# One transformer layer: mixed attention branches, output projection and squared-ReLU MLP

A Trainium2 kernel in Tile, and a series of changes to it. Each change is traced through the code, then its result is given.

The kernel normalises x, projects it with split weights (an F32R high part and a low remainder, three matmuls per product), runs three kinds of attention unit (`Nsa`, `Sb`, `Dil`), then the output projection and the MLP. Two Python streams are interleaved on a modelled `clock`: the attention units, and a `filler` generator that traces projections and later the MLP. Delayed callbacks in `pending` trace transposes and stores, and keys in `done` tell a unit when its operands in `q_d`, `k_d`, `v_d` or `nq_d` may be loaded. Heads live in 11 SBUF slots counted by `live`; weights pass through `wraw`, `whi` and `wlo` slots. Semaphores follow the traced order of reads and writes, so what the Python code must get right is that order and the slot demand.

## The inputs

The reference program's inputs, by name, type and shape:

~~~text
x: float32 [1, 1024, 1024]
norm_mix: float32 [1, 1024]
norm_mlp: float32 [1, 1024]
w_in: float32 [1, 1024, 2956]
qk_gain_nsa: float32 [1, 4, 64]
qk_gain_dil: float32 [1, 2, 64]
cmp_pe: float32 [1, 2, 32, 64]
cmp_w1: float32 [1, 2, 2048, 128]
cmp_w2: float32 [1, 2, 128, 64]
w_out: float32 [1, 768, 1024]
w_up: float32 [1, 1024, 4096]
w_down: float32 [1, 4096, 1024]
~~~

## The kernel

This version passes the check below. Parts that the changes do not touch are left out, as marked.

~~~python
from contextlib import ExitStack
import numpy as np
import concourse.bass as bass
import concourse.tile as tile
from concourse import mybir
from concourse._compat import with_exitstack
from concourse.masks import make_identity
F32 = mybir.dt.float32
F32R = mybir.dt.float32r
AF = mybir.ActivationFunctionType
OP = mybir.AluOpType
AX = mybir.AxisListType.X
S, D, HD, DFF = 1024, 1024, 64, 4096
NB = S // 128
EPS = 1e-6
WMAX = 268
SLOPES = [float(v) for v in np.exp2(-8.0 * np.arange(1, 11, dtype=np.float32) / np.float32(10)).astype(np.float32)]
A, B = slice(0, 64), slice(64, 128)
DIL_PAIRS = [((1, 0), (2, 0)), ((0, 0), (0, 1)), ((1, 1), (2, 1))]
def _w_in_groups():
    kv, gate, dil, sb = 256, 640, 652, 1804
    r = lambda c, n=64: list(range(c, c + n))
# ... lines 23 to 33 left out
W_GROUPS = _w_in_groups()
W_OFF = {}
# ... lines 36 to 40 left out
def tile_trunk(ctx, tc, x, xT, w_in, w_out, w_up, w_down, cw1, cw2, small, t_nsa, t_dil, out):
    nc = tc.nc
    PS = bass.MemoryType.PSUM
    consts = ctx.enter_context(tc.tile_pool(name="consts", bufs=1))
    stat = ctx.enter_context(tc.tile_pool(name="stat", bufs=6))
    psum = ctx.enter_context(tc.tile_pool(name="psum", bufs=1, space=PS))
    dram = ctx.enter_context(tc.tile_pool(name="dram", bufs=1, space=bass.MemoryType.DRAM))
    def ps_dense():
        return psum.tile([128, 512], F32, tag="dense", bufs=2, name="pd")
    def ps_s():
        return psum.tile([128, 512], F32, tag="s", bufs=3, name="pscore")
    def ps_tp():
        return psum.tile([128, 512], F32, tag="tp", bufs=2, name="ptp")
    def ps_o():
        return psum.tile([128, 512], F32, tag="o", bufs=1, name="po")
    cat_d = dram.tile([768, S], F32, name="cat_d")
    xch = dram.tile([2, 2, 2, 512, 2], F32, name="xch")
    q_d, k_d, v_d = [dram.tile([6, 2, 128, S], F32, name=n) for n in ("q_d", "k_d", "v_d")]
    kl_d = dram.tile([6, 128, S], F32, name="kl_d")
    nq_d = dram.tile([4, 128, 512], F32, name="nq_d")
    q_r, k_r, v_r, kl_r = [t.bitcast(F32R) for t in (q_d, k_d, v_d, kl_d)]
    sm_t = consts.tile([128, 53], F32, name="sm_t")
    gains, g1, g2, peT = sm_t[:, 0:5], sm_t[:, 5:13], sm_t[:, 13:21], sm_t[:, 21:53]
    ident = consts.tile([128, 128], F32, name="ident")
    mhalf = consts.tile([128, 1], F32, name="mhalf")
    qg = consts.tile([128, 13], F32, name="qg")
    gates = consts.tile([128, NB, 12], F32, name="gates")
    rs = consts.tile([128, 6, NB], F32, name="rs")
    r_n, e_n, nr_n, e_p, r2 = rs[:, 0], rs[:, 1], rs[:, 2], rs[:, 3], rs[:, 4]
    kc_d = consts.tile([128, 64], F32R, name="kc_d")
    kc_l = consts.tile([64, 64], F32R, name="kc_l")
    v_c = consts.tile([64, 128], F32R, name="v_c")
    def put_hi(dst, src, g=None):
        if g is None:
            nc.scalar.copy(dst, src)
        else:
            nc.scalar.activation(dst, src, AF.Copy, scale=g)
    def put(dst_hi, dst_lo, src, g=None, pool=False):
        put_hi(dst_hi, src, g)
        if g is None:
            eng = nc.gpsimd if pool else nc.vector
            eng.tensor_tensor(dst_lo, src, dst_hi.bitcast(F32), op=OP.subtract)
        else:
            nc.vector.scalar_tensor_tensor(dst_lo, src, g, dst_hi.bitcast(F32), op0=OP.mult, op1=OP.subtract)
    actx = ExitStack()
    hctx = ExitStack()
    slots = actx.enter_context(tc.tile_pool(name="slots", bufs=11))
    ckp = actx.enter_context(tc.tile_pool(name="ck", bufs=10))
    ptp = actx.enter_context(tc.tile_pool(name="pT", bufs=3))
    tabs = actx.enter_context(tc.tile_pool(name="tabs", bufs=1))
    hpool = hctx.enter_context(tc.tile_pool(name="hT", bufs=1, side="right"))
    wpool = hctx.enter_context(tc.tile_pool(name="wpool", bufs=3, side="right"))
    stg = hctx.enter_context(tc.tile_pool(name="stg", bufs=6, side="right"))
    hT_hi = hpool.tile([128, 8, S], F32R, name="hT_hi")
    hT_lo = hpool.tile([128, 8, S], F32R, name="hT_lo")
    r_bc = hpool.tile([128, S], F32, name="r_bc")
    def slot(name, dt=F32R):
        return slots.tile([128, S], dt, tag="slot", name=name)
    def ck(name, dt=F32):
        return ckp.tile([128, 2 * WMAX], dt, tag="ck", name=name)
    def sg_t(name, dt=F32):
        return stg.tile([128, 2 * WMAX], dt, tag="stg", name=name)
    def load_w(key):
        if key[0] == 'w1':
            n, pieces, src, o0 = 128, 2, cw1[key[1]], 0
        else:
            n = len(W_GROUPS[key])
            pieces, src, o0 = 1 if n == 128 else 2, w_in, W_OFF[key]
        res = []
        for i in range(pieces):
            k = 8 if key[0] == 'w1' else 8 // pieces
            o = o0 + i * k * n
            hi = wpool.tile([128, 4 * WMAX], F32R, tag="whi", name="whi")
            lo = wpool.tile([128, 4 * WMAX], F32R, tag="wlo", name="wlo")
            m = k * n // 2
            for c in (0, m):
                raw = wpool.tile([128, 2 * WMAX], F32, tag="wraw", bufs=WRAW, name="wraw")[:, :m]
                nc.sync.dma_start(raw, src[:, o + c:o + c + m])
                put(hi[:, c:c + m], lo[:, c:c + m], raw, pool=True)
            res.append(tuple(t[:, :k * n].rearrange("p (k c) -> p k c", c=n) for t in (hi, lo)))
        return res
    def w_at(W, d, total=8):
        hi, lo = W[d * len(W) // total]
        return hi[:, d % (total // len(W))], lo[:, d % (total // len(W))]
    def by_residue(t):
        return t.rearrange("p (j u r) -> p j r u", j=2, r=4)
    def tokens(t, d, tb, perm):
        if not perm:
            return t[:, d, 128 * tb:128 * tb + 128]
        return by_residue(t[:, d])[:, tb // 4, tb % 4]
    clock = [0.0]
    pending = []
    WRAW = 2
    FLIP, START, END = 1.6, 5.0, 2.5
    SLOTS = 11
    live = [4]
    blocked = [False]
    class At:
        def __init__(self, t):
            self.t = t
    def take(n):
        while live[0] + n > SLOTS:
            blocked[0] = True
            yield None
        blocked[0] = False
        live[0] += n
    def free(n):
        live[0] -= n
    def later(delay, f):
        pending.append((clock[0] + delay, f))
    def run_due(all_=False):
        while pending and (all_ or pending[0][0] <= clock[0]):
            pending.pop(0)[1]()
    def tick(cost):
        clock[0] += cost
        run_due()
    def proj_tok(W, n, tb, perm):
        ps = ps_dense()
        for d in range(8):
            whi, wlo = w_at(W, d)
            for j, (a, b) in enumerate(((hT_hi, whi), (hT_hi, wlo), (hT_lo, whi))):
                nc.tensor.matmul(ps[:, :n], tokens(a, d, tb, perm), b,
                                 start=(d == 0 and j == 0), stop=(d == 7 and j == 2))
            yield 0.00128 * n
        return ps
    def proj_T_step(ps, W, half, d):
        cs = slice(512 * half, 512 * half + 512)
        whi, wlo = w_at(W, d)
        for j, (a, b) in enumerate(((whi, hT_hi), (wlo, hT_hi), (whi, hT_lo))):
            nc.tensor.matmul(ps, a, b[:, d, cs], start=(d == 0 and j == 0), stop=(d == 7 and j == 2))
    def proj_T(W, half):
        ps = ps_dense()
        for d in range(8):
            proj_T_step(ps, W, half, d)
            yield 0.65
        return ps
    def normed_blocks(W, n, nh, tb0, e_t, perm=False, scaled=0):
# ... lines 178 to 184 left out
        ss = stat.tile([128, 2, 4], F32, tag="hss", bufs=3, name="hss")
        s = ss[:, :, :nh]
        nc.vector.tensor_reduce(s, sv.rearrange("p t (h d) -> p t h d", d=64), axis=AX, op=OP.add)
        nc.vector.scalar_tensor_tensor(s, s, 1.0 / HD, e_t[:, tb0:tb0 + 2].unsqueeze(2).to_broadcast([128, 2, nh]),
                                       op0=OP.mult, op1=OP.add)
        nc.gpsimd.tensor_tensor(s, s, mhalf.unsqueeze(2).to_broadcast([128, 2, nh]), op=OP.pow)
        if scaled:
# ... lines 192 to 198 left out
    def pair_T(v2, c0):
        tp = ps_tp()
        for i in range(4):
            nc.tensor.transpose(tp[:, 128 * i:128 * i + 128], v2[i // 2][:, i % 2, c0:c0 + 128], ident)
        return tp
    w_ahead, w_keys = [], [('sbq', 0), ('sbk', 0), ('sbv', 0), ('sbq', 1), ('sbk', 1), 'kvc', ('sbv', 1), ('w1', 0),
                           ('dv', 0), ('w1', 1), ('dqk', 0), ('dqk', 1), ('dv', 1), ('dqk', 2), ('dv', 2),
                           ('sbq', 2), ('sbk', 2), ('sbv', 2), 'kv', 'q']
    def fetch_w():
        w_ahead.append(load_w(w_keys.pop(0)))
    def next_w():
        while w_keys and len(w_ahead) < 2:
            fetch_w()
        return w_ahead.pop(0)
    nc.sync.dma_start(sm_t, small)
    fetch_w()
    make_identity(nc, ident)
    ident_r, ahead = [consts.tile([128, 128], F32R, name=n) for n in ("ident_r", "ahead")]
    nc.scalar.copy(ident_r, ident)
    msk = hpool.tile([128, 128], F32, tag="diag", bufs=2, name="msk")
    nc.gpsimd.memset(msk, 0.0)
    nc.gpsimd.affine_select(out=msk, in_=msk, pattern=[[-1, 128]], base=0, channel_multiplier=1,
                            compare_op=OP.is_gt, fill=-1e30)
    nc.scalar.copy(ahead, msk)
    nc.vector.memset(mhalf, -0.5)
    ones = hpool.tile([128, 128], F32, name="ones")
    nc.vector.memset(ones, 1.0)
    pqk = [ps_dense(), ps_dense()], [ps_s(), ps_s()]
    Wqk = [w_ahead.pop(0)]
    for d in range(8):
        xr = slot("xr", F32)
        nc.sync.dma_start(xr, xT[128 * d:128 * d + 128])
        put(hT_hi[:, d], hT_lo[:, d], xr, g1[:, d:d + 1])
        if d == 0:
            Wqk.append(load_w(w_keys.pop(0)))
        for W, pp in zip(Wqk, pqk):
            for half in range(2):
                proj_T_step(pp[half], W, half, d)
        clock[0] += 2.6
        if d == 5:
            fetch_w()
    raw0 = [slot("raw0", F32) for _ in range(3)]
    ebc = slot("ebc", F32)
    for t, pp in zip(raw0, pqk):
        for half in range(2):
            nc.scalar.copy(t[:, 512 * half:512 * half + 512], pp[half])
    for tb in range(NB):
        xr = slot("xs", F32)
        nc.gpsimd.dma_start(xr, x[128 * tb:128 * tb + 128])
        nc.scalar.activation(ebc, xr, AF.Square, accum_out=r_n[:, tb:tb + 1])
    nc.vector.tensor_scalar(r_n, r_n, 1.0 / D, EPS, op0=OP.mult, op1=OP.add)
    nc.vector.tensor_scalar(e_n, r_n, EPS, None, op0=OP.mult)
    nc.gpsimd.tensor_tensor(r_n, r_n, mhalf.to_broadcast([128, NB]), op=OP.pow)
    nc.vector.tensor_scalar(nr_n, r_n, -1.0, None, op0=OP.mult)
    def spread(col, dst, q):
        tp = ps_tp()
        for i in range(4):
            dg = hpool.tile([128, 128], F32, tag="diag", bufs=2, name="diag")
            nc.vector.tensor_scalar(dg, ident, col[:, 4 * q + i:4 * q + i + 1], None, op0=OP.mult)
            nc.tensor.matmul(tp[:, 128 * i:128 * i + 128], ones, dg, start=True, stop=True)
        nc.scalar.copy(dst[:, 512 * q:512 * q + 512], tp)
    def spread_all():
        for q in range(2):
            spread(r_n, r_bc, q)
            spread(e_n, ebc, q)
    def residue_order():
        tp = ps_tp()
        for b in range(NB):
            nc.tensor.transpose(tp[:, b:b + 1], by_residue(ebc[0:1])[:, b // 4, b % 4], ident[0:1, 0:1])
        nc.vector.tensor_copy(e_p, tp[:, 0:NB])
    for h in range(10):
        src = gains[:, 0:1] if h < 4 else gains[:, 2:3]
        sl = SLOPES[6 + h] if h < 4 else SLOPES[h - 4] * (1 if h < 6 else 4)
        nc.vector.tensor_scalar(qg[:, h:h + 1], src, 0.125 / sl, None, op0=OP.mult)
    for p, pair in enumerate(DIL_PAIRS):
        for r, u in zip((A, B), pair):
            i = 4 + 2 * u[0] + u[1]
            nc.vector.tensor_copy(qg[r, 10 + p:11 + p], qg[r, i:i + 1])
    nsa = {}
    def nsa_kv(W_kv):
        yield from take(6)
        ks_d, kw_d, ks_l, kw_l, v_s, v_w = [slot(n) for n in ("ks_d", "kw_d", "ks_l", "kw_l", "v_s", "v_w")]
        nsa['sel'], nsa['win'] = (ks_d, ks_l[A], v_s), (kw_d, kw_l[A], v_w)
        for half in range(2):
            v2 = []
            for tb0 in (4 * half, 4 * half + 2):
                v = yield from normed_blocks(W_kv, 268, 2, tb0, e_n, scaled=2)
                v2.append(v)
                ts = slice(tb0, tb0 + 2)
                for vt, c in ((v_s, 128), (v_w, 192)):
                    w = vt.rearrange("p (t c) -> p t c", t=8)[:, ts]
                    put(w[:, :, 0:64], w[:, :, 64:128], v[:, :, c:c + 64])
                for i in range(2):
                    nc.scalar.activation(gates[:, tb0 + i], v[:, i, 256:268], AF.Exp, scale=nr_n[:, tb0 + i:tb0 + i + 1])
                nc.vector.tensor_scalar(gates[:, ts], gates[:, ts], 1.0, None, op0=OP.add)
                nc.vector.reciprocal(gates[:, ts], gates[:, ts])
            def fin(half=half, v2=v2):
                cs = slice(512 * half, 512 * half + 512)
                tp = pair_T(v2, 0)
                for r, kd, kl in ((A, ks_d, ks_l), (B, kw_d, kw_l)):
                    put(kd[A, cs], kl[A, cs], tp[r], gains[r, 1:2])
                    put_hi(kd[B, cs], tp[r], gains[r, 1:2])
            later(6.0, fin)
    def nsa_q(W_q, half):
        v2 = []
        for i in range(2):
            v2.append((yield from normed_blocks(W_q, 256, 4, 4 * half + 2 * i, e_n)))
        if half == 0:
            yield from take(2)
        def fin(p):
            tp = pair_T(v2, 128 * p)
            if half == 0:
                t = nsa['q', 0, p] = slot("nq").rearrange("p (h t) -> p h t", h=2)
                t = [t[:, 0], t[:, 1]]
            else:
                t = [sg_t("tnq", F32R)[:, :512] for _ in range(2)]
            for i, r in ((0, A), (1, B)):
                put(t[i][A], t[i][B], tp[r], qg[r, 2 * p + i:2 * p + i + 1])
                if half == 1:
                    nc.sync.dma_start(nq_d[2 * p + i], t[i].bitcast(F32))
        for p in range(2):
            later(6.0, lambda p=p: fin(p))
    def compress(c, rawT, W):
        yield from take(3)
        R = slot("R", F32)
# ... lines 324 to 336 left out
    def hidden(c, Rs, W):
# ... lines 338 to 341 left out
        for l in range(16):
            R = Rs[l // 8][:, :, 64 * (l % 8):64 * (l % 8) + 64]
# ... lines 344 to 380 left out
    def fin2(kx):
        tp = ps_tp()
        nc.tensor.transpose(tp[:64, :64], kx, ident[:64, :64])
        put(kc_d[A], kc_l, tp[:64, :64], gains[A, 4:5])
        put_hi(kc_d[B], tp[:64, :64], gains[A, 4:5])
        later(4.0, lambda: done.add('cmp'))
    ntab = tabs.tile([128, 1217], F32, name="ntab")
    nc.sync.dma_start(ntab, t_nsa)
    dtab = tabs.tile([128, 512], F32, name="dtab")
    nc.sync.dma_start(dtab, t_dil)
    t_sel, t_edge, t_cmp, vm = ntab[:, 0:S], ntab[:, S:S + 128], ntab[:, S + 128:S + 192], ntab[:, S + 192:S + 193]
    def put_rows(dst, pair, cs, same, swapped):
        for t, first, step in ((same, A, 192 * S), (swapped, B, 64 * S)):
            base = dst[pair, 0, first, cs]
            ap = bass.AP(tensor=base.tensor, offset=base.offset, ap=[[step, 2]] + [list(e) for e in base.ap])
            nc.sync.dma_start(ap, t.bitcast(F32))
    def spill_qk(pair, j, cs, hi, lo):
        if j == 0:
            put_rows(q_d, pair, cs, hi, lo)
        else:
            put_rows(k_d, pair, cs, hi, hi)
            nc.sync.dma_start(kl_d[pair, :, cs], lo.bitcast(F32))
    def end_T(src, pair, j, half):
        cs = slice(512 * half, 512 * half + 512)
        t, hi, lo = sg_t("tq")[:, :512], sg_t("thi", F32R)[:, :512], sg_t("tlo", F32R)[:, :512]
        nc.vector.tensor_tensor(t, src, r_bc[:, cs], op=OP.mult)
        put(hi, lo, t, pool=True)
        spill_qk(pair, j, cs, hi, lo)
    def spill_T(W, pair, j, half):
        ps = yield from proj_T(W, half)
        end_T(ps, pair, j, half)
    def end_v(src, pair, half, perm):
        cs = slice(512 * half, 512 * half + 512)
        t = sg_t("vt")[:, :512]
        if not perm:
            nc.vector.tensor_tensor(t, src, r_bc[:, cs], op=OP.mult)
        else:
            s4, r4 = [a.rearrange("p (u r) -> p r u", r=4) for a in (src, r_bc[:, cs])]
            nc.vector.tensor_tensor(t.rearrange("p (r u) -> p r u", r=4), s4, r4, op=OP.mult)
        def fin():
            tp = ps_tp()
            for i in range(4):
                nc.tensor.transpose(tp[:, 128 * i:128 * i + 128], t[:, 128 * i:128 * i + 128], ident)
            tv = tp.rearrange("p (t c) -> p t c", t=4)
            for h in range(2):
                vs = sg_t("vs", F32R)
                w = vs[:, :512].rearrange("p (t c) -> p t c", t=4)
                put(w[:, :, 0:64], w[:, :, 64:128], tv[:, :, 64 * h:64 * h + 64])
                nc.sync.dma_start(v_d[pair, h, :, cs], vs[:, :512].bitcast(F32))
        later(2.5, fin)
    def spill_v(W, pair, perm, half):
        ps = yield from proj_T(W, half)
        end_v(ps, pair, half, perm)
# ... lines 434 to 439 left out
        def fin(j, g):
            tp = pair_T(v2, 128 * j)
            hi, lo = sg_t("thi", F32R)[:, :512], sg_t("tlo", F32R)[:, :512]
            put(hi, lo, tp, g)
            spill_qk(pair, j, slice(512 * half, 512 * half + 512), hi, lo)
# ... lines 445 to 476 left out
    def scores(q, r, n, kd, kl, masked=False):
        ps = ps_s()
        w = 128 * kd.shape[1] if len(kd.shape) == 3 else kd.shape[1]
        o = ps[:, :w] if len(kd.shape) == 2 else ps[:, :w].rearrange("p (j c) -> p j c", c=128)
        cs = slice(128 * n, 128 * n + 128)
        nc.tensor.matmul(o, q[:, cs], kd, start=True, stop=False)
        if masked:
            nc.tensor.matmul(o[:, w - 128:w], ident_r, ahead, start=False, stop=False)
        nc.tensor.matmul(o, q[r, cs], kl, start=False, stop=True)
        return ps
    def biased(ps, w, table, slope, p, acc, prev):
        nc.vector.tensor_tensor_reduce(out=p, in0=ps[:, :w], in1=table, scale=-slope,
                                       scalar=3.0e38 if prev is None else prev,
                                       op0=OP.add, op1=OP.min, accum_out=acc)
    def expo(p, nm, acc):
        nc.scalar.activation(p, p, AF.Exp, bias=nm, scale=-1.0, accum_out=acc)
    def times(p, c):
        nc.vector.tensor_scalar(p, p, c, None, op0=OP.mult)
    def pv(segs):
# ... lines 496 to 507 left out
        def flip(grp):
            tp = ps_tp()
            hi = ptp.tile([128, 512], F32R, tag="pThi", name="pThi")
            lo = ptp.tile([128, 512], F32R, tag="pTlo", name="pTlo")
# ... lines 512 to 554 left out
    def fold(po, w=256):
        tmp = stat.tile([64, 512], F32, tag="otmp", bufs=2, name="otmp")[:, :w]
        nc.scalar.copy(tmp, po[B, :w])
        nc.vector.tensor_tensor(tmp, po[A, :w], tmp, op=OP.add)
        return tmp
    class Unit:
# ... lines 561 to 563 left out
        slots = 0
        def load(self):
            pass
        def end(self):
            pass
    class Nsa(Unit):
        def __init__(self, hp, n):
            self.hp, self.n, self.ent = hp, n, [[], []]
            tiles = 2 * (n + 1 + min(n + 1, 5))
            self.cost_a, self.cost_b = 0.107 * (tiles + 2), 0.215 * (tiles + 2)
            self.half, self.need = n // 4, ('cmp', 'q0') if n < 4 else ('q1',)
            self.slots = int(n == 4)
        def load(self):
            if self.slots:
                t = nsa['q', 1, self.hp] = slot("nq").rearrange("p (h t) -> p h t", h=2)
                hs = slice(2 * self.hp, 2 * self.hp + 2)
                nc.gpsimd.dma_start(t, nq_d.bitcast(F32R)[hs].rearrange("h p t -> p h t"))
        def end(self):
            if self.n % 4 == 3:
                free(1)
            if (self.hp, self.n) == (1, NB - 1):
                free(6)
# ... lines 586 to 614 left out
        def probs(self):
# ... lines 616 to 618 left out
            self.st = {h: stat.tile([128, 16], F32, tag="st", name="st") for h in hs}
# ... lines 620 to 627 left out
            for h in hs:
                pcs[h] = ckp.tile([128, 192], F32, tag="sm", bufs=4, name="pc")
# ... lines 630 to 635 left out
        def out(self):
            n, hp = self.n, self.hp
            po = yield from pv([(0, [((a[0], b[0]), a[1], a[2]) for a, b in zip(*self.ent)])])
            tmp = fold(po)
            dst = cat_d[128 * hp:128 * hp + 128, 128 * n:128 * n + 128]
            nc.sync.dma_start(dst.rearrange("(h d) t -> d h t", h=2), tmp.rearrange("p (h t) -> p h t", h=2))
    class Sb(Unit):
        def __init__(self, p, i, m):
            self.p, self.i, self.m = p, i, m
            tiles = 4 * m + 3
            self.cost_a, self.cost_b = 0.107 * tiles, 0.215 * tiles
            self.half, self.need = m // 2, (('sb', p, m // 2),)
            self.slots = 0 if i or m % 2 else 3 * (self.half + 1)
        def load(self):
            if self.slots:
                sb_heads[self.p, self.half] = load_heads(self.p, self.half)
        def end(self):
            if self.i == 1 and self.m % 2 == 1:
                free(3 * (self.half + 1))
# ... lines 655 to 674 left out
        def probs(self):
            self.head = sb_heads[self.p, self.half][self.i]
            self.a, self.after = [{}, {}], {}
            for c0 in (512, 0):
                for n in (2 * self.m, 2 * self.m + 1):
                    if c0 < 128 * (n + 1):
                        self.weights(n, c0)
                        yield 0.00084 * min(512, 128 * (n + 1) - c0)
        def out(self):
            m, v = self.m, self.head[3]
            order = [2 * m, 2 * m + 1] + list(reversed(range(2 * m)))
            po = yield from pv([(0, [((self.a[0].get(j), self.a[1][j]), v[:, 128 * j:128 * j + 128], 128)
                                     for j in order])])
            tmp = fold(po)
            row = 384 + 128 * self.p + 64 * self.i
            nc.sync.dma_start(cat_d[row:row + 64, 256 * m:256 * m + 256], tmp)
    sb_heads = {}
    class Dil(Unit):
        def __init__(self, h, half):
            self.h, self.half = h, half
            self.slots = 5 * (half + 1)
            self.need = (('dil', 0), ('dil', 1)) if h == 0 else (('dil', 1), ('dil', 2))
        def end(self):
            free(self.slots)
        def load(self):
            h, hd = self.h, {}
            hd[1], hd[2] = load_heads(3 + 2 * h, self.half)
            hd[0] = load_heads(4, self.half, (h,))[0]
            self.hd = hd
        def probs(self):
            h, half, hd = self.h, self.half, self.hd
            sl = [SLOPES[2 * g + h] for g in range(3)]
            self.stN, self.stP, self.oN, self.oP = [stat.tile([128, 4, 2], F32, tag="stx", bufs=8, name="stx")
                                                    for _ in range(4)]
            stN, stP = self.stN, self.stP
            acc_t = stat.tile([128, 4], F32, tag="dacc", bufs=2, name="dacc")
# ... lines 711 to 756 left out
        def coef(self, st, ot):
            c = stat.tile([128, 3, 4], F32, tag="dcoef", bufs=4, name="dcoef")
# ... lines 759 to 765 left out
            nc.vector.tensor_tensor(m, m, c[:, 2], op=OP.add)
            nc.vector.tensor_scalar(m, m, 1e-30, None, op0=OP.max)
            nc.vector.reciprocal(m, m)
            nc.vector.tensor_tensor(m, m, c[:, 1], op=OP.mult)
            return m
        def out(self):
# ... lines 772 to 775 left out
            for ro in range(4):
                times(pp[ro], cP[:, ro:ro + 1])
                keys = ((1, 0), (2, 0)) if half == 0 else ((1, 0), (1, 1), (2, 1), (2, 0))
                segs.append((128 * ro, [((pp[ro, g, kb],), hd[g][3][:, 512 * kb + 128 * ro:512 * kb + 128 * ro + 128], 128)
                                        for g, kb in keys]))
            po = yield from pv(segs)
            nc.scalar.copy(cat.rearrange("p (u r) -> p r u", r=4), fold(po, 512).rearrange("p (r u) -> p r u", r=4))
            segs = []
            for i0 in (0, 2):
                blk = [{}, {}]
                for i in range(2):
                    n = 4 * half + i0 + i
                    b0 = max(0, n - 1)
                    p = pn[i0 // 2]
                    times(p[:, 256 * i:256 * i + 128 * (n + 1 - b0)], cN[:, i0 + i:i0 + i + 1])
# ... lines 791 to 794 left out
                keys = [m] + ([m - 1] if m else []) + [m + 1]
                segs.append((128 * i0, [((blk[0].get(b), blk[1].get(b)), hd[0][3][:, 128 * b:128 * b + 128], 128)
                                        for b in keys]))
            po = yield from pv(segs)
            nc.vector.tensor_tensor(cat, cat, fold(po, 512), op=OP.add)
            nc.sync.dma_start(cat_d[256 + 64 * h:320 + 64 * h, 512 * half:512 * half + 512], cat)
    late = {}
    def open_late():
        hctx.close()
        late['xh', 0] = ctx.enter_context(tc.tile_pool(name="xh0", bufs=1, side="right"))
        late['mp'] = ctx.enter_context(tc.tile_pool(name="mlp", bufs=2, side="right"))
    def open_half(half):
        xh = late['xh', half]
        acc = late['acc', half] = xh.tile([128, 4, D], F32, name="acc")
        late['h2', half] = [xh.tile([128, 8, 512], F32R, name=n) for n in ("h2_hi", "h2_lo")]
        for tb in range(4):
            t0 = 512 * half + 128 * tb
            nc.sync.dma_start(acc[:, tb], x[t0:t0 + 128])
    def load_rows(src, rows, c0, hi, lo):
        raw = late['mp'].tile([128, 512], F32, tag="raw", bufs=4, name="raw")
        nc.sync.dma_start(raw, src[rows, c0:c0 + 512])
        put(hi, lo, raw, pool=True)
    NP = DFF // 256
    OUT_PAIRS = ((3, 4), (5, 2), (0, 1))
    out_rows = [(w_out, pr) for pr in OUT_PAIRS]
    down_rows = [(w_down, (2 * i, 2 * i + 1)) for i in range(NP)]
    row_q = [(src, pr, nh) for src, pr in out_rows + down_rows[:-1] + out_rows + down_rows[-1:] + down_rows
             for nh in range(2)]
    rows_ahead = []
    def fetch_rows():
        if row_q:
            src, pr, nh = row_q.pop(0)
            w = []
            for f in pr:
                hi, lo = [late['mp'].tile([128, 512], F32R, tag=t, bufs=4, name=t) for t in ("wdhi", "wdlo")]
                load_rows(src, slice(128 * f, 128 * f + 128), 512 * nh, hi, lo)
                w.append((hi, lo))
            rows_ahead.append(w)
    def hid_tiles(pool=None):
        return [(pool or late['mp']).tile([128, 512], F32R, tag=t, bufs=4, name=t) for t in ("hidhi", "hidlo")]
    def down(half, hids, scaled=False, after=None):
        acc = late['acc', half]
        for nh in range(2):
            os_ = slice(512 * nh, 512 * nh + 512)
            w = rows_ahead.pop(0)
            for tb in range(4):
                cs = slice(128 * tb, 128 * tb + 128)
                ps = ps_dense()
                k, last = 0, 3 * len(hids) - 1
                for (hh, hl), (wh, wl) in zip(hids, w):
                    for a, b in ((hh, wh), (hh, wl), (hl, wh)):
# ... lines 846 to 848 left out
                if scaled:
                    t = 4 * half + tb
                    nc.vector.scalar_tensor_tensor(acc[:, tb, os_], ps, r2[:, t:t + 1], acc[:, tb, os_],
                                                   op0=OP.mult, op1=OP.add)
                else:
                    nc.vector.tensor_tensor(acc[:, tb, os_], ps, acc[:, tb, os_], op=OP.add)
                if after is not None:
                    after(nh, tb)
            fetch_rows()
    def load_cat(half, pr):
        res = []
        for kc in pr:
            hi, lo = hid_tiles(late.get('cat') if half else None)
            load_rows(cat_d, slice(128 * kc, 128 * kc + 128), 512 * half, hi, lo)
            res.append((hi, lo))
        return res
    last_of = {(5, 2): 8, (0, 1): 0}
    def out_proj(half):
        cat = load_cat(half, OUT_PAIRS[0])
        for pr in OUT_PAIRS[1:] + (None,):
            while half == 0 and pr is not None and left[0] > last_of[pr]:
                yield None
            if left[0] == 0:
                phase[0] = 1
            nxt = load_cat(half, pr) if pr else None
            yield from down(half, cat)
            cat = nxt
    def ln2(half):
        acc, (h2_hi, h2_lo) = late['acc', half], late['h2', half]
        r = r2[:, 4 * half:4 * half + 4]
        for tb in range(4):
            for nh in range(2):
                junk = late['mp'].tile([128, 512], F32, tag="sqr", bufs=2, name="junk")
                nc.scalar.activation(junk, acc[:, tb, 512 * nh:512 * nh + 512], AF.Square,
                                     accum_out=ss2[:, 8 * half + 2 * tb + nh:8 * half + 2 * tb + nh + 1])
        s2 = ss2[:, 8 * half:8 * half + 8].rearrange("p (t n) -> p t n", n=2)
        nc.vector.tensor_tensor(r, s2[:, :, 0], s2[:, :, 1], op=OP.add)
        nc.vector.tensor_scalar(r, r, 1.0 / D, EPS, op0=OP.mult, op1=OP.add)
        nc.vector.reciprocal(r, r)
        for d in range(8):
            tp = ps_tp()
            for i in range(4):
                nc.tensor.transpose(tp[:, 128 * i:128 * i + 128], acc[:, i, 128 * d:128 * d + 128], ident)
            put(h2_hi[:, d], h2_lo[:, d], tp, g2[:, d:d + 1])
            yield 0.43
    def load_up(f):
        hi, lo = [late['mp'].tile([128, D], F32R, tag=t, bufs=2, name=t) for t in ("uphi", "uplo")]
        for c in (0, 512):
            load_rows(w_up, slice(128 * f, 128 * f + 128), c, hi[:, c:c + 512], lo[:, c:c + 512])
        return hi, lo
    def up(half, U, hids):
# ... lines 900 to 902 left out
        for d in range(8):
            ds = slice(128 * d, 128 * d + 128)
            for j, (a, b) in enumerate(((uhi, h2_hi), (ulo, h2_hi), (uhi, h2_lo))):
                nc.tensor.matmul(ps, a[:, ds], b[:, d], start=(d == 0 and j == 0), stop=(d == 7 and j == 2))
            yield 0.65
        h = late['mp'].tile([128, 512], F32, tag="sqr", bufs=2, name="sqr")
        nc.scalar.activation(h, ps, AF.Relu)
        nc.vector.tensor_tensor(h, h, h, op=OP.mult)
        hh, hl = hid_tiles()
        put(hh, hl, h)
        hids.append((hh, hl))
    def mlp(half):
        def store(nh, tb):
            t0 = 512 * half + 128 * tb
            os_ = slice(512 * nh, 512 * nh + 512)
            nc.sync.dma_start(out[t0:t0 + 128, os_], late['acc', half][:, tb, os_])
        U = load_up(0)
        hids = []
        for fp in range(NP + 1):
            nxt = []
            if fp < NP:
                for i in range(2):
                    f = 2 * fp + i
                    V = load_up(f + 1) if f + 1 < 2 * NP else None
                    yield from up(half, U, nxt)
                    U = V
            if fp > 0:
                yield from down(half, hids, True, store if fp == NP else None)
            hids = nxt
            yield None
    def until(g, n):
        for c in g:
            if c is None:
                n -= 1
                if n == 0:
                    return
            else:
                yield c
    done = set()
    left = [0]
    def flag(*keys):
        later(0.0, lambda: done.update(keys))
    def beside(main, side, n=1):
        for c in main:
            yield c
            for _ in range(n if side is not None else 0):
                next(side, None)
    def filler():
        W = next_w()
# ... lines 952 to 957 left out
        for half in range(2):
            cs = slice(512 * half, 512 * half + 512)
            for j in range(2):
                end_T(raw0[j][:, cs], 0, j, half)
            end_v(raw0[2][:, cs], 0, half, False)
        free(3)
        later(8.0, lambda: done.update((('sb', 0, 0), ('sb', 0, 1))))
        for j in range(2):
            W = next_w()
            for half in range(2):
                yield from spill_T(W, 1, j, half)
        W = next_w()
        yield from take(1)
# ... lines 971 to 975 left out
        for c, (pair, perm) in enumerate(((1, False), (3, DIL_PAIRS[0][0][0] > 0))):
            W = next_w()
            side = yield from compress(c, rawT, next_w())
            for half in range(2):
                yield from beside(spill_v(W, pair, perm, half), side, 2)
            yield from beside(side, None)
            if c == 0:
                flag(('sb', 1, 0), ('sb', 1, 1))
        free(1)
        for p in range(3):
            perm = DIL_PAIRS[p][0][0] > 0
            W = next_w()
            for half in range(2):
                yield from spill_dqk(W, p, half)
            if p > 0:
                W = next_w()
                for half in range(2):
                    yield from spill_v(W, 3 + p, perm, half)
            flag(('dil', p))
        for j in range(3):
            W = next_w()
            for half in range(2):
                yield from (spill_T(W, 2, j, half) if j < 2 else spill_v(W, 2, False, half))
        flag(('sb', 2, 0), ('sb', 2, 1))
        yield from nsa_kv(next_w())
        W = next_w()
        yield from nsa_q(W, 0)
        later(4.0, lambda: done.add('q0'))
        yield from nsa_q(W, 1)
        done.add('q1')
        while pending:
            yield None
        open_late()
        fetch_rows()
        fetch_rows()
        open_half(0)
        t = clock[0]
        while clock[0] < t + 10.0 and left[0]:
            yield None
        yield from out_proj(0)
        yield from ln2(0)
        yield from until(mlp0, NP - 1)
    mlp0 = mlp(0)
    ss2 = consts.tile([128, 16], F32, name="ss2")
    fl = filler()
    more = [True]
    def step():
        if not more[0]:
            run_due(True)
            return None
        try:
            c = next(fl)
        except StopIteration:
            more[0] = False
            return None
        if c is not None:
            tick(c)
            fill_left[phase[0]] -= c
        return c
    def fill(t):
        while t > 0:
            c = step()
            if c is None:
                return
            t -= c
    LEAD, WAIT, LEAST, MOST = 0.3, 10.0, 0.4, 4.0
    debt = [0.0]
    phase = [0]
    fill_left, units_left = [290.0, 318.0], [66.0, 138.0]
    def spend(cost, half):
        tick(cost)
        units_left[half] -= cost
        debt[0] += cost * min(MOST, max(LEAST, fill_left[phase[0]] / max(units_left[half], 1.0)))
        while debt[0] > 0:
            c = step()
            if c is None:
                debt[0] = 0.0
            else:
                debt[0] -= c
    units = [Sb(p, i, m) for p in range(2) for i in range(2) for m in range(2)]
    units += [Dil(0, 0), Dil(1, 0)]
    units += [Sb(2, i, m) for i in range(2) for m in range(2)]
    units += [Nsa(hp, n) for hp in range(2) for n in range(4)]
    left[0] = len(units)
    units += [Nsa(hp, n) for hp in range(2) for n in range(4, NB)]
    units += [Sb(p, i, m) for p in range(2) for i in range(2) for m in range(2, 4)]
    units += [Dil(0, 1), Dil(1, 1)]
    units += [Sb(2, i, m) for i in range(2) for m in range(2, 4)]
    def is_done(u):
        return all(k in done for k in u.need)
    def prefetch(u):
        if u.ready_at is None and is_done(u) and live[0] + u.slots <= SLOTS:
            live[0] += u.slots
            u.load()
            u.ready_at = clock[0] + WAIT
    def ready(u):
        while not is_done(u) and not blocked[0]:
            if step() is None and not blocked[0]:
                run_due(True)
        prefetch(u)
        if u.ready_at is None:
            return False
        fill(u.ready_at - clock[0])
        return True
    def drive(g, half):
        for c in g:
            if isinstance(c, At):
                fill(c.t - clock[0])
            else:
                spend(c, half)
    def probs(u):
        u.start = clock[0] + START
        yield from u.probs()
        u.start = max(u.start, clock[0] + END)
    def both(a, b):
        ga, gb = probs(a), b.out()
        fa = fb = 0.0
        at = b.start
        while ga is not None or gb is not None:
            use_a = gb is None or (ga is not None and (fa / a.cost_a <= fb / b.cost_b + LEAD or clock[0] < at))
            if not use_a:
                fill(at - clock[0])
            try:
                c = next(ga if use_a else gb)
            except StopIteration:
                if use_a:
# ... lines 1102 to 1131 left out
    drive(probs(units[0]), 0)
    for i, u in enumerate(units):
        for v in units[i + 1:i + 3]:
            prefetch(v)
        run(u, units[i + 1] if i + 1 < len(units) else None)
        if u.half == 0:
            left[0] -= 1
    while more[0]:
        step()
    run_due(True)
    actx.close()
    late['xh', 1] = ctx.enter_context(tc.tile_pool(name="xh1", bufs=1))
    open_half(1)
    late['cat'] = ctx.enter_context(tc.tile_pool(name="cat1", bufs=4))
    for c in until(mlp0, 1):
        pass
    for g in (out_proj(1), mlp0, ln2(1), mlp(1)):
        for c in g:
            pass
def _tables():
    neg = np.float32(-1e30)
    t = np.arange(128)[:, None]
    def bias(d, ok):
        return np.where(ok, -d, neg).astype(np.float32)
# ... lines 1156 to 1162 left out
def kernel(x, norm_mix, norm_mlp, w_in, qk_gain_nsa, qk_gain_dil, cmp_pe, cmp_w1, cmp_w2, w_out, w_up, w_down):
    import concourse.bacc as _bacc
    from concourse.bass_utils import run_bass_kernel_spmd as _run
    (x, norm_mix, norm_mlp, w_in, gn, gd, pe, cw1, cw2, w_out, w_up, w_down) = [
        np.ascontiguousarray(a)[0] for a in (x, norm_mix, norm_mlp, w_in, qk_gain_nsa, qk_gain_dil, cmp_pe, cmp_w1,
                                             cmp_w2, w_out, w_up, w_down)]
    two = lambda a, b: np.concatenate([a, b])[:, None]
    small = np.concatenate([two(gn[0], gn[0]), two(gn[2], gn[3]), two(gd[0], gd[0]), two(gd[1], gd[1]),
                            two(gn[1], gn[1]), norm_mix.reshape(8, 128).T, norm_mlp.reshape(8, 128).T,
# ... lines 1172 to 1177 left out
              'small': small}
    arrays['t_nsa'], arrays['t_dil'] = _tables()
    arrays = {f"in_{n}_dram": np.ascontiguousarray(a) for n, a in arrays.items()}
    nc = _bacc.Bacc("TRN2", target_bir_lowering=False, num_devices=1)
    args = [nc.dram_tensor(n, a.shape, mybir.dt.from_np(a.dtype), kind="ExternalInput").ap() for n, a in arrays.items()]
    args.append(nc.dram_tensor("out_0_dram", (S, D), F32, kind="ExternalOutput").ap())
    with tile.TileContext(nc) as tc:
        tile_trunk(tc, *args)
    r = _run(nc, [arrays], core_ids=[0])
    return r.results[0]["out_0_dram"].reshape(1, S, D)
~~~

## The check

Each version is built for the chip and then run in the instruction-level simulator with its race detector on. The run must end, and the outputs must be finite and agree with the reference within bounds. A version can fail by a data race (a PSUM bank conflict among them), a semaphore race, a deadlock, NaN or inf, wrong values, a read of memory that it has not written, or a refusal by the build. The simulator fills memory that was never written with NaN and refuses most reads of bytes that still belong to an earlier tile. Tile gives a tile its slot at its first write; tiles of one tag take their slots in the order in which the code first writes them, while other ready work may be reordered; a deadlock over slots is found when the kernel is built.

## Change 1, to the kernel above

~~~diff
--- before.py
+++ after.py
@@ -106,19 +106,33 @@
         else:
             n = len(W_GROUPS[key])
             pieces, src, o0 = 1 if n == 128 else 2, w_in, W_OFF[key]
-        res = []
+        res, parts = [], []
+        k = 8 if key[0] == 'w1' else 8 // pieces
         for i in range(pieces):
-            k = 8 if key[0] == 'w1' else 8 // pieces
             o = o0 + i * k * n
             hi = wpool.tile([128, 4 * WMAX], F32R, tag="whi", name="whi")
             lo = wpool.tile([128, 4 * WMAX], F32R, tag="wlo", name="wlo")
             m = k * n // 2
-            for c in (0, m):
-                raw = wpool.tile([128, 2 * WMAX], F32, tag="wraw", bufs=WRAW, name="wraw")[:, :m]
-                nc.sync.dma_start(raw, src[:, o + c:o + c + m])
-                put(hi[:, c:c + m], lo[:, c:c + m], raw, pool=True)
+            parts += [(o + c, hi[:, c:c + m], lo[:, c:c + m]) for c in (0, m)]
             res.append(tuple(t[:, :k * n].rearrange("p (k c) -> p k c", c=n) for t in (hi, lo)))
-        return res
+        def load(part):
+            m = part[1].shape[1]
+            raw = wpool.tile([128, 2 * WMAX], F32, tag="wraw", bufs=2, name="wraw")[:, :m]
+            nc.sync.dma_start(raw, src[:, part[0]:part[0] + m])
+            return raw
+        raws = [load(p) for p in parts[:2]]
+        def split():
+            for i, (_, hi, lo) in enumerate(parts):
+                put(hi, lo, raws[i], pool=True)
+                if i + 2 < len(parts):
+                    raws.append(load(parts[i + 2]))
+                if i % 2:
+                    yield
+        return res, split()
+    def end_load(w):
+        for _ in w[1]:
+            pass
+        return w[0]
     def w_at(W, d, total=8):
         hi, lo = W[d * len(W) // total]
         return hi[:, d % (total // len(W))], lo[:, d % (total // len(W))]
@@ -130,7 +144,7 @@
         return by_residue(t[:, d])[:, tb // 4, tb % 4]
     clock = [0.0]
     pending = []
-    WRAW = 2
+    DMA, SB0 = 4, 12
     FLIP, START, END = 1.6, 5.0, 2.5
     SLOTS = 11
     live = [4]
@@ -204,14 +218,20 @@
     w_ahead, w_keys = [], [('sbq', 0), ('sbk', 0), ('sbv', 0), ('sbq', 1), ('sbk', 1), 'kvc', ('sbv', 1), ('w1', 0),
                            ('dv', 0), ('w1', 1), ('dqk', 0), ('dqk', 1), ('dv', 1), ('dqk', 2), ('dv', 2),
                            ('sbq', 2), ('sbk', 2), ('sbv', 2), 'kv', 'q']
-    def fetch_w():
-        w_ahead.append(load_w(w_keys.pop(0)))
+    def fetch_w(wait=DMA):
+        w = load_w(w_keys.pop(0))
+        w_ahead.append(w)
+        for i in (1, 2):
+            later(i * wait, lambda: next(w[1], None))
     def next_w():
-        while w_keys and len(w_ahead) < 2:
+        if not w_ahead:
             fetch_w()
-        return w_ahead.pop(0)
+        res = end_load(w_ahead.pop(0))
+        if w_keys and not w_ahead:
+            fetch_w()
+        return res
     nc.sync.dma_start(sm_t, small)
-    fetch_w()
+    Wqk = [end_load(load_w(w_keys.pop(0)))]
     make_identity(nc, ident)
     ident_r, ahead = [consts.tile([128, 128], F32R, name=n) for n in ("ident_r", "ahead")]
     nc.scalar.copy(ident_r, ident)
@@ -224,13 +244,12 @@
     ones = hpool.tile([128, 128], F32, name="ones")
     nc.vector.memset(ones, 1.0)
     pqk = [ps_dense(), ps_dense()], [ps_s(), ps_s()]
-    Wqk = [w_ahead.pop(0)]
     for d in range(8):
         xr = slot("xr", F32)
         nc.sync.dma_start(xr, xT[128 * d:128 * d + 128])
         put(hT_hi[:, d], hT_lo[:, d], xr, g1[:, d:d + 1])
         if d == 0:
-            Wqk.append(load_w(w_keys.pop(0)))
+            Wqk.append(end_load(load_w(w_keys.pop(0))))
         for W, pp in zip(Wqk, pqk):
             for half in range(2):
                 proj_T_step(pp[half], W, half, d)
@@ -961,7 +980,7 @@
                 end_T(raw0[j][:, cs], 0, j, half)
             end_v(raw0[2][:, cs], 0, half, False)
         free(3)
-        later(8.0, lambda: done.update((('sb', 0, 0), ('sb', 0, 1))))
+        later(SB0, lambda: done.update((('sb', 0, 0), ('sb', 0, 1))))
         for j in range(2):
             W = next_w()
             for half in range(2):
~~~

The change breaks load_w into raw loads issued at once and a split generator that later callbacks or end_load advance, keeps one group ahead, and lengthens the first ('sb', 0) delay. Two things are to be checked: whether every part of a group's hi and lo is written before a matmul reads it, and whether the whi, wlo and wraw slots a deferred split needs come free without a circular wait.

`load_w` returns `res, split()` with two raws loaded. `split` traces one `put(hi, lo, raws[i], pool=True)` for each of 2 or 4 parts and, at i = 0 and 1 of a four-part group, appends the loads of parts 2 and 3, so `raws[i]` always belongs to part i. Callbacks at 4 and 8 may advance it, but every consumer gets its group from `next_w` or `Wqk`, and both pass through `end_load`, which exhausts the generator. All puts precede the group's first matmul.

`next_w` calls `fetch_w` only with `w_ahead` empty and the popped group exhausted, so one unsplit group exists. The two `wraw` slots are written group by group: raw 2 follows put 0, raw 3 follows put 1, and no other group's raw comes between. While `compress` runs, ('sbv', 1) and ('w1', 0) hold 1 + 2 = 3 `whi` slots, equal to `bufs=3`. The group ahead waits there for matmuls on weights already split, which need no `wraw` tile, so no circle closes.

Verdict: it passes the check.

Result: the version passed the check.

## Change 2, on top of change 1

~~~diff
--- before.py
+++ after.py
@@ -144,7 +144,7 @@
         return by_residue(t[:, d])[:, tb // 4, tb % 4]
     clock = [0.0]
     pending = []
-    DMA, SB0 = 4, 12
+    DMA, SB0, OPEN = 4.0, 8.0, 10.0
     FLIP, START, END = 1.6, 5.0, 2.5
     SLOTS = 11
     live = [4]
@@ -162,6 +162,7 @@
         live[0] -= n
     def later(delay, f):
         pending.append((clock[0] + delay, f))
+        pending.sort(key=lambda e: e[0])
     def run_due(all_=False):
         while pending and (all_ or pending[0][0] <= clock[0]):
             pending.pop(0)[1]()
@@ -216,8 +217,8 @@
             nc.tensor.transpose(tp[:, 128 * i:128 * i + 128], v2[i // 2][:, i % 2, c0:c0 + 128], ident)
         return tp
     w_ahead, w_keys = [], [('sbq', 0), ('sbk', 0), ('sbv', 0), ('sbq', 1), ('sbk', 1), 'kvc', ('sbv', 1), ('w1', 0),
-                           ('dv', 0), ('w1', 1), ('dqk', 0), ('dqk', 1), ('dv', 1), ('dqk', 2), ('dv', 2),
-                           ('sbq', 2), ('sbk', 2), ('sbv', 2), 'kv', 'q']
+                           ('dv', 0), ('w1', 1), 'kv', 'q', ('dqk', 0), ('dqk', 1), ('dv', 1), ('dqk', 2), ('dv', 2),
+                           ('sbq', 2), ('sbk', 2), ('sbv', 2)]
     def fetch_w(wait=DMA):
         w = load_w(w_keys.pop(0))
         w_ahead.append(w)
@@ -834,7 +835,7 @@
         nc.sync.dma_start(raw, src[rows, c0:c0 + 512])
         put(hi, lo, raw, pool=True)
     NP = DFF // 256
-    OUT_PAIRS = ((3, 4), (5, 2), (0, 1))
+    OUT_PAIRS = ((3, 4), (0, 1), (5, 2))
     out_rows = [(w_out, pr) for pr in OUT_PAIRS]
     down_rows = [(w_down, (2 * i, 2 * i + 1)) for i in range(NP)]
     row_q = [(src, pr, nh) for src, pr in out_rows + down_rows[:-1] + out_rows + down_rows[-1:] + down_rows
@@ -881,7 +882,7 @@
             load_rows(cat_d, slice(128 * kc, 128 * kc + 128), 512 * half, hi, lo)
             res.append((hi, lo))
         return res
-    last_of = {(5, 2): 8, (0, 1): 0}
+    last_of = {(0, 1): 4, (5, 2): 0}
     def out_proj(half):
         cat = load_cat(half, OUT_PAIRS[0])
         for pr in OUT_PAIRS[1:] + (None,):
@@ -1001,6 +1002,12 @@
             if c == 0:
                 flag(('sb', 1, 0), ('sb', 1, 1))
         free(1)
+        yield from nsa_kv(next_w())
+        W = next_w()
+        yield from nsa_q(W, 0)
+        later(4.0, lambda: done.add('q0'))
+        yield from nsa_q(W, 1)
+        done.add('q1')
         for p in range(3):
             perm = DIL_PAIRS[p][0][0] > 0
             W = next_w()
@@ -1016,12 +1023,6 @@
             for half in range(2):
                 yield from (spill_T(W, 2, j, half) if j < 2 else spill_v(W, 2, False, half))
         flag(('sb', 2, 0), ('sb', 2, 1))
-        yield from nsa_kv(next_w())
-        W = next_w()
-        yield from nsa_q(W, 0)
-        later(4.0, lambda: done.add('q0'))
-        yield from nsa_q(W, 1)
-        done.add('q1')
         while pending:
             yield None
         open_late()
@@ -1029,13 +1030,14 @@
         fetch_rows()
         open_half(0)
         t = clock[0]
-        while clock[0] < t + 10.0 and left[0]:
+        while clock[0] < t + OPEN:
             yield None
         yield from out_proj(0)
         yield from ln2(0)
         yield from until(mlp0, NP - 1)
     mlp0 = mlp(0)
     ss2 = consts.tile([128, 16], F32, name="ss2")
+    EARLY = 1
     fl = filler()
     more = [True]
     def step():
@@ -1057,14 +1059,14 @@
             if c is None:
                 return
             t -= c
-    LEAD, WAIT, LEAST, MOST = 0.3, 10.0, 0.4, 4.0
+    LEAD, WAIT, LEAST, MOST = 0.3, 5.0, 0.4, 4.0
     debt = [0.0]
     phase = [0]
-    fill_left, units_left = [290.0, 318.0], [66.0, 138.0]
+    fill_left, units_left = [200.0, 345.0], [62.0, 130.0]
     def spend(cost, half):
         tick(cost)
-        units_left[half] -= cost
-        debt[0] += cost * min(MOST, max(LEAST, fill_left[phase[0]] / max(units_left[half], 1.0)))
+        units_left[phase[0]] -= cost
+        debt[0] += cost * min(MOST, max(LEAST, fill_left[phase[0]] / max(units_left[phase[0]], 1.0)))
         while debt[0] > 0:
             c = step()
             if c is None:
@@ -1072,11 +1074,13 @@
             else:
                 debt[0] -= c
     units = [Sb(p, i, m) for p in range(2) for i in range(2) for m in range(2)]
+    units += [Nsa(hp, n) for hp in range(2) for n in range(4)]
     units += [Dil(0, 0), Dil(1, 0)]
+    nsa_b = [Nsa(hp, n) for hp in range(2) for n in range(4, NB)]
+    units += nsa_b[:EARLY]
     units += [Sb(2, i, m) for i in range(2) for m in range(2)]
-    units += [Nsa(hp, n) for hp in range(2) for n in range(4)]
-    left[0] = len(units)
-    units += [Nsa(hp, n) for hp in range(2) for n in range(4, NB)]
+    units += nsa_b[EARLY:]
+    left[0] = sum(u.half == 0 for u in units)
     units += [Sb(p, i, m) for p in range(2) for i in range(2) for m in range(2, 4)]
     units += [Dil(0, 1), Dil(1, 1)]
     units += [Sb(2, i, m) for i in range(2) for m in range(2, 4)]
@@ -1200,7 +1204,7 @@
     nc = _bacc.Bacc("TRN2", target_bir_lowering=False, num_devices=1)
     args = [nc.dram_tensor(n, a.shape, mybir.dt.from_np(a.dtype), kind="ExternalInput").ap() for n, a in arrays.items()]
     args.append(nc.dram_tensor("out_0_dram", (S, D), F32, kind="ExternalOutput").ap())
-    with tile.TileContext(nc) as tc:
+    with tile.TileContext(nc, schedule_with_timeline_sim=True) as tc:
         tile_trunk(tc, *args)
     r = _run(nc, [arrays], core_ids=[0])
     return r.results[0]["out_0_dram"].reshape(1, S, D)
~~~

The change sorts pending by due time, moves the NSA projections and units earlier, reorders OUT_PAIRS, retunes pacing, and turns on schedule_with_timeline_sim. Two things are to be checked: whether every fin that writes q_d, k_d, v_d or nq_d is traced before a unit's load reads it, and whether each last_of threshold implies that the cat_d rows of its pair are already written.

`end_v` queues `fin` at 2.5; the ('sb', 0) keys come at 8.0 from the same clock. `flag` uses 0.0, so it sorts ahead of the half-1 `fin`, but the half-0 `fin` has half 1's 8 × 0.65 = 5.2 before the flag. Sb and Dil units of half 0 load first, with 3 slots instead of 6 for Sb, and use tokens below 512; those of half 1 stand behind `nsa_b[EARLY:]`, seven units that cost far more than 2.5. The fins of `spill_dqk`, whose delay is not printed, have two `spill_v` passes, 10.4, before the later of the two keys that a Dil unit needs. 'q0' leads its fins by 2.0, which `WAIT` = 5.0 covers inside `nsa_q(W, 1)`. 'q1' is added at once, 6.0 before the `nq_d` stores; `Nsa(0, 4)` is `units[18]`, behind two Dil units, and `Dil(0, 0)` needs ('dil', 1), which lies at least two `spill_v` passes, 16 × 0.65 = 10.4, after 'q1'.

`left[0]` counts 22 half-0 units in order: 8 Sb, 8 Nsa, 2 Dil, 4 `Sb(2, i, m)`. Blocks 0 and 1 are Nsa rows 0 to 255. The threshold 4 needs 18 units finished, and the Nsa units are the 9th to 16th. Blocks 5 and 2 are rows 640 to 767 from `Sb(2, i, m)` and 256 to 383 from Dil; threshold 0 needs all 22. Each gate implies its stores.

Verdict: it passes the check.

Result: the version passed the check.

## Change 3, on top of change 2

~~~diff
--- before.py
+++ after.py
@@ -835,7 +835,7 @@
         nc.sync.dma_start(raw, src[rows, c0:c0 + 512])
         put(hi, lo, raw, pool=True)
     NP = DFF // 256
-    OUT_PAIRS = ((3, 4), (0, 1), (5, 2))
+    OUT_PAIRS = ((3, 4), (5, 2), (0, 1))
     out_rows = [(w_out, pr) for pr in OUT_PAIRS]
     down_rows = [(w_down, (2 * i, 2 * i + 1)) for i in range(NP)]
     row_q = [(src, pr, nh) for src, pr in out_rows + down_rows[:-1] + out_rows + down_rows[-1:] + down_rows
@@ -882,7 +882,7 @@
             load_rows(cat_d, slice(128 * kc, 128 * kc + 128), 512 * half, hi, lo)
             res.append((hi, lo))
         return res
-    last_of = {(0, 1): 4, (5, 2): 0}
+    last_of = {(5, 2): 8, (0, 1): 0}
     def out_proj(half):
         cat = load_cat(half, OUT_PAIRS[0])
         for pr in OUT_PAIRS[1:] + (None,):
~~~

The change puts pair (5, 2) before (0, 1) in OUT_PAIRS and sets last_of to 8 for (5, 2) and 0 for (0, 1), leaving the order of units alone. Two things are to be checked: whether the rows fetched through row_q still pair with the cat_d blocks in down, and whether all half-0 Dil and Sb(2) units have stored to cat_d when load_cat reads (5, 2).

`row_q` is built from `out_rows`, and `out_rows` from `OUT_PAIRS`; `out_proj` walks the same tuple, and `down` pops one entry of `rows_ahead` per nh. The order moves on both sides together, so `w_out` rows of blocks 5 and 2 still meet `cat_d` blocks 5 and 2.

`left[0]` starts at 22 half-0 units and falls in the order of `units`: 8 Sb with p below 2, 8 Nsa, 2 Dil, then 4 `Sb(2, i, m)`. Block 2 is written by Dil, block 5 (rows 640 to 767) by `Sb(2, i, m)`. The loop on `left[0] > last_of[pr]` lets go at 8, after 14 units, with two Nsa, both Dil and all four `Sb(2, i, m)` still counted.

After the ('sb', 2) flag the filler waits for `pending` to empty and for `OPEN`, and neither wait looks at `left`. The four `Sb(2, i, m)` cannot start before that flag; they cost about 6.4, and the `out` of `Nsa(0, 4)`, paired with the first of them, costs 0.215 × 22 = 4.7, together more than the 10.0 of `OPEN`. So `load_cat(half, pr)` is traced while `Sb(2, i, m)` stores are outstanding. With even one left, 1 > 8 is false, and the read of 128 × 512 elements of block 5 includes 64 × 256 of `cat_d` that no store has reached, which hold NaN.

Verdict: it produces NaN or inf.

Result: the version produced NaN or inf.

~~~text
NonfiniteError: cat_d_66 has 16384 nan elements, 25%
~~~

## Change 4, on top of change 1

~~~diff
--- before.py
+++ after.py
@@ -162,6 +162,7 @@
         live[0] -= n
     def later(delay, f):
         pending.append((clock[0] + delay, f))
+        pending.sort(key=lambda e: e[0])
     def run_due(all_=False):
         while pending and (all_ or pending[0][0] <= clock[0]):
             pending.pop(0)[1]()
@@ -980,7 +981,7 @@
                 end_T(raw0[j][:, cs], 0, j, half)
             end_v(raw0[2][:, cs], 0, half, False)
         free(3)
-        later(SB0, lambda: done.update((('sb', 0, 0), ('sb', 0, 1))))
+        later(8.0, lambda: done.update((('sb', 0, 0), ('sb', 0, 1))))
         for j in range(2):
             W = next_w()
             for half in range(2):
~~~

The change keeps pending sorted by due time instead of by insertion and sets the delay of the ('sb', 0) keys to 8.0. Two things are to be checked: whether each fin that writes q_d, k_d or v_d is traced before load_heads reads those rows on the strength of a done key, and whether nsa['q', 0, p] is filled before an Nsa unit's probs uses it.

`later` now orders `pending` by due time, so a short delay can pass a `fin` queued earlier. For ('sb', 0) both `end_v` fins are due at 2.5 and the keys at 8.0 from one clock; `end_T` stores at once. `flag` uses 0.0 and passes the half-1 `fin`, but the half-0 `fin` has half 1's eight yields of 0.65, 5.2 in all, before the flag. Units of half 0 load first: `load_heads` is given that half, Sb reserves 3 slots rather than 6, and m < 2 uses blocks 0 to 3. Half-1 Sb and Dil units stand behind Nsa units that need 'q1', two `nsa_q` passes after the last flag. The fins of `spill_dqk`, whose delay is not printed, have two `spill_v` passes, 10.4, before the later of the two keys that a Dil unit needs.

`nsa_q` queues its fins at 6.0 and 'q0' comes at 4.0, so the key leads by 2.0. `prefetch` then sets `ready_at` to the clock plus 10.0, and `ready` spends it in `fill`. The filler is in `nsa_q(W, 1)`: four token blocks of 8 × 0.00128 × 256, about 10.5, with no `take`. The fins that set `nsa['q', 0, p]` run within it.

Verdict: it passes the check.

Result: the version passed the check.

## Change 5, on top of change 1

~~~diff
--- before.py
+++ after.py
@@ -162,6 +162,7 @@
         live[0] -= n
     def later(delay, f):
         pending.append((clock[0] + delay, f))
+        pending.sort(key=lambda e: e[0])
     def run_due(all_=False):
         while pending and (all_ or pending[0][0] <= clock[0]):
             pending.pop(0)[1]()
~~~

The change sorts pending by due time after each later call, so callbacks run by deadline rather than in the order they were queued. Two things are to be checked: whether nsa['q', 0, p] is filled before an Nsa unit that needs 'q0' uses it, and whether the keys given to flag enter done only when the v_d, q_d and k_d stores they stand for precede any load_heads read.

`nsa_q(W, 0)` queues two fins at 6.0, and 'q0' is queued at 4.0 from the same clock, so sorting lets the key enter `done` 2.0 before `nsa['q', 0, p]` is set. An Nsa unit with n < 4 has `slots` 0 and an empty load; `prefetch` gives it `ready_at` = clock + `WAIT`, 10.0 later, and `ready` calls `fill` for that time. The filler is then in `nsa_q(W, 1)`, whose four token blocks yield 8 × 0.00128 × 256 each, about 10.5 in all, without a `take`. Each of these yields ticks the clock, so both fins run before the unit goes on.

`flag` queues at 0.0 and so overtakes the half-1 `fin` of `end_v`, due at 2.5. The half-0 `fin` was queued before half 1's 8 × 0.65 = 5.2 and has run. The next loads are of half 0: `load_heads` receives the half, Dil reserves 5 slots instead of 10, and Sb with m < 2 reads blocks 0 to 3. `end_T` stores q and k without delay; the fins of `spill_dqk`, whose delay is not printed, have two `spill_v` passes, 10.4, before the later of the two keys that a Dil unit needs. Half-1 Sb and Dil units follow Nsa units needing 'q1', over 20 clock after the last flag.

Verdict: it passes the check.

Result: the version passed the check.
